# A change to a kernel

A Trainium2 kernel in raw Bass. Each change is traced through the code before it is run; then its result is given, and at the end why.

## The inputs

From the reference program:

~~~python
D_MODEL = 2048
BATCH = 1
SEQ = 256
DEPTH = 2
GRID_W = 64
HEAD_DIM = 128
A_HEADS = 8
A_KV_HEADS = 2
B_HEADS = 4
B_Q_LORA = 512
B_KV_LORA = 256
B_NOPE = 128
B_ROPE = 64
B_V = 128
C_HEADS = 4
WIN_ROWS = 8
WIN_COLS = 16
D_MIX = A_HEADS * HEAD_DIM + B_HEADS * B_V + C_HEADS * HEAD_DIM
Q_BLOCK = 128
ROPE_THETA = 10000.0
NORM_EPS = 1e-6
IN_SPLITS = (
    A_HEADS * HEAD_DIM,
    A_KV_HEADS * HEAD_DIM,
    A_KV_HEADS * HEAD_DIM,
    A_HEADS * HEAD_DIM,
    B_Q_LORA,
    B_KV_LORA,
    B_ROPE,
    B_HEADS * B_V,
    C_HEADS * HEAD_DIM,
    C_HEADS * HEAD_DIM,
    C_HEADS * HEAD_DIM,
    C_HEADS * HEAD_DIM,
)
D_IN = sum(IN_SPLITS)
DEPTH_2 = 1
MIX_WIDTH = D_MODEL
NSA_HEAD_DIM = 64
NSA_HEADS = (MIX_WIDTH // 2) // NSA_HEAD_DIM
NSA_KV_HEADS = max(1, NSA_HEADS // 4)
NSA_GROUP = NSA_HEADS // NSA_KV_HEADS
NSA_WIDTH = NSA_HEADS * NSA_HEAD_DIM
NSA_KV_WIDTH = NSA_KV_HEADS * NSA_HEAD_DIM
CMP_LEN = 32
CMP_STRIDE = 16
CMP_HIDDEN = 128
EPS = 1e-6
def setup_inputs(seed=0):
    out = dict(first_inputs(seed))
    for name, value in second_inputs(seed + 1).items():
        if name != "x":
            out[name + "_2"] = value
    return out
def setup_inputs(seed=0):
    import zlib
    import numpy as np
    out = dict(_drawn_inputs(seed))
    spreads = {}
    factors = {'b_q_norm': 2.673,
     'b_ada_2': 7.85,
     'g_norm_mix_2': 8.0,
     'g_norm_ffn_2': 26.553,
     'g_norm_final_2': 8.058,
     'cmp_pe_k_2': 8.0,
     'cmp_pe_v_2': 43.693,
     'cmp_k_w1_2': 3.299,
     'cmp_k_w2_2': 3.147,
     'g_nsa_out_2': 64.0,
     'g_ret_out_2': 8.0,
     'peer_u_2': 2.669}
    for name, (base, spread) in spreads.items():
        noise = np.random.default_rng([zlib.crc32(name.encode()), seed]).standard_normal(out[name].shape)
        drawn = base * np.exp(spread * noise) if base else spread * noise
        out[name] = __import__('jax').numpy.asarray(drawn.astype(out[name].dtype))
    for name, factor in factors.items():
        out[name] = (out[name] * factor).astype(out[name].dtype)
    return out
~~~

## The kernel

This version passes the check below. Parts that the changes do not touch are left out, as marked.

~~~python
from contextlib import ExitStack
import numpy as np
import concourse.bass as bass
from concourse import mybir
P = 128
F32 = mybir.dt.float32
F32R = mybir.dt.float32r
BF16 = mybir.dt.bfloat16
U32 = mybir.dt.uint32
ALU = mybir.AluOpType
ACT = mybir.ActivationFunctionType
AX = mybir.AxisListType.X
SEQ, DM = 256, 2048
T = SEQ // P
KD = DM // P
LAYERS = 2
HD = 128
# ... lines 18 to 20 left out
NSA_HEADS, NSA_D = 16, 64
CMP_LEN, CMP_STRIDE = 32, 16
NCMP = (SEQ - CMP_LEN) // CMP_STRIDE + 1
# ... lines 24 to 26 left out
MODS = 6
R = 4
UNIT = 2048
TM_G, FM_G, LAT_G, WO_G = 6, 6, 1, 4
LAYER_G = TM_G + FM_G + LAT_G + WO_G
TM2_G, FM2_G, CMP_G, WQ_G = 3, 10, 1, 4
G_TM2 = LAYERS * LAYER_G
G_FM2 = G_TM2 + TM2_G
G_CMP = G_FM2 + FM2_G
G_WO2 = G_CMP + CMP_G
G_WQ = G_WO2 + WO_G
G_EXP = G_WQ + WQ_G
PARTS = 4
PART = KEYS // PARTS
PART_G = PART // R
EXPERT_ORDER = ("U0", "U1", "V0", "U2", "V1", "U3", "V2", "V3")
G_OF = {name: G_EXP + i * PART_G for i, name in enumerate(EXPERT_ORDER)}
HALVED = "V2"
PASS_G = PART_G // 2
GROUPS = G_EXP + len(EXPERT_ORDER) * PART_G
BATCH = 8
# ... lines 48 to 50 left out
ADA_TM, ADA_FM, ADA_WO = 20, 20, 16
# ... lines 52 to 55 left out
A_WO2 = A_FM2 + ADA_FM2
assert A_WO2 + ADA_WO2 == ADA_UNITS
MOD_CUTS = (0, A_TM2 // 2, A_WO2 // 2, ADA_UNITS // 2)
A_Q, A_K, A_V, B_CQ, C_V, B_CKV, B_KR, TM_W = 0, 1024, 1280, 1536, 2048, 2560, 2816, 3072
# ... lines 60 to 100 left out
class Steps:
    def __init__(self, eng, sem):
        self.eng, self.sem, self.base, self.n = eng, sem, 0, 0
    def region(self, base):
        self.base, self.n = base, 0
    def __call__(self, ins):
        ins.then_inc(self.sem, 1)
# ... lines 108 to 114 stand in the diff
ACTS = WL + 2 * UNIT
GATE_PARTS = 3
TOKEN_COLS = 128
def block(nc, stream, ada, cond, small, const1, const2, decays, keys, nbr_bias, g_post, g_final, x, out):
# ... lines 119 to 121 left out
    def sem(name):
        return ctx.enter_context(nc.semaphore(name))
    with ctx:
        X = sb("X", [P, T, DM])
# ... lines 126 to 128 left out
        mod = sb("mod", [P, MODS * KD])
        mod_parts = sb("mod_parts", [P, ADA_UNITS])
        gsc = sb("gsc", [P, 2, KD])
        stat = sb("stat", [P, 384])
# ... lines 133 to 148 left out
        hh, hl = hhl[:, :, 0, :], hhl[:, :, 1, :]
        wh, wl = sb("wh", [P, 2, UNIT], F32R), sb("wl", [P, 2, UNIT], F32R)
        act_e = [sb("act0", [P, PART, SEQ]), sb("act1", [P, PART, SEQ])]
        ps = ctx.enter_context(nc.psum_tensor("ps", [P, 8, 512], F32))
        def area(at, *dims, buf=BIG):
            n = int(np.prod(dims))
            v = buf[:, at:at + n]
            if len(dims) == 1:
                return v
            names = "abcd"[:len(dims)]
            spec = "p (" + " ".join(names) + ") -> p " + " ".join(names)
            return v.rearrange(spec, **dict(zip(names, dims)))
# ... lines 161 to 166 left out
        Xn = area(ACTS, T, DM)
        hT = area(ACTS + 6144, KD, SEQ)
        Y = area(ACTS, T, DM)
        crow = area(256, 2, ADA_UNIT)
        PT = area(ACTS, T, TM_W)
        PF = area(ACTS + 6144, FM_C, SEQ)
        OT = PF[:, 0:KD, :]
# ... lines 174 to 186 left out
        gpost = area(ACTS + 6144 + KD * SEQ, DM)
        lsquares = area(ROT, T, 512)
# ... lines 189 to 199 left out
        OT2 = [PF2[:, NQ:NQ + 8, :], PF2[:, RG:RG + 8, :]]
# ... lines 201 to 238 left out
        ss2, rstd2 = stat[:, 0:2], stat[:, 2:4]
# ... lines 240 to 242 left out
        ms2 = stat[:, 140:142]
        gw = area(144, T, NGATE, buf=stat)
        cmx, crs = stat[:, 240:272], stat[:, 272:304]
# ... lines 246 to 251 stand in the diff
        a_ready = [sem(f"a_ready{s}") for s in range(2)]
        a_used = sem("a_used")
        loaded, cond_ready = sem("loaded"), sem("cond_ready")
# ... lines 255 to 265 stand in the diff
        qk_ready, tr_full, tr_done, lt_done = sem("qk_ready"), sem("tr_full"), sem("tr_done"), sem("lt_done")
        lat_done, qpe_ready, kpe_full, kpe_done = sem("lat_done"), sem("qpe_ready"), sem("kpe_full"), sem("kpe_done")
# ... lines 268 to 271 left out
        yrs_done = sem("yrs_done")
        pe_passed, pool_passed, dve_passed = sem("pe_passed"), sem("pool_passed"), sem("dve_passed")
# ... lines 274 to 284 left out
        g1_full = sem("g1_full")
# ... lines 286 to 289 left out
        hh_done, hl_done = sem("hh_done"), sem("hl_done")
        nh_done, nl_done = sem("nh_done"), sem("nl_done")
# ... lines 292 to 297 left out
        TM_N = TM_G + WO_G
        N_TM2 = LAYERS * TM_N
        N_WO2 = N_TM2 + TM2_G
        N_FM = LAYERS * FM_G * R
        N_WQ = N_FM + FM2_G * R
        N_U = N_WQ + WQ_G * R
# ... lines 304 to 306 left out
        def _(sp):
# ... lines 308 to 319 left out
            for t in range(T):
                sp.wait_ge(fin_ready, t + 1)
                sp.dma_start(out[0, t * P:(t + 1) * P, :], X[:, t, :]).then_inc(out_done, 16)
            sp.wait_ge(out_done, 16 * T)
        @blk.tensor
        def _(pe):
# ... lines 326 to 328 left out
            def settle():
                pe.sem_inc(pe_passed, 1)
            def keep_awake(n, bank):
                for _ in range(n):
# ... lines 333 to 341 stand in the diff
                        for kk in range(4):
                            w, k = slice(kk * 512, kk * 512 + cols), 4 * s + kk
                            first, end = k == 0, k == KD - 1
                            o = ps[:, 2 * pair + t, 0:cols]
                            mm(o, hh[:, k, tok], wh[:, s % 2, w], start=first, stop=False)
# ... lines 347 to 356 stand in the diff
                    last = mm(ps[:, 4 + c, 0:SEQ], wl[:, c % 2, w], hh[:, k, :], start=False, stop=(k == KD - 1),
                              skip_group_check=True)
                last.then_inc(unit_done, 1)
            def up_narrow(g, c, n):
# ... lines 361 to 363 left out
                for k in range(KD):
                    w = slice(k * P, (k + 1) * P)
                    mm(o, wh[:, c % 2, w], hh[:, k, :], start=(k == 0), stop=False)
# ... lines 367 to 392 stand in the diff
                    for c in range(R):
                        up(l * LAYER_G + i + TM_G, c, l * FM_C + i * R + c)
# ... lines 395 to 411 left out
                def scores(j):
                    i, pair = j // 2, 2 * (j % 2)
# ... lines 414 to 476 left out
                for j in range(ROUNDS):
                    i, pair, buf = j // 2, 2 * (j % 2), j % 2
# ... lines 479 to 498 left out
                                      start=(kt == 0), stop=(kt == 1))
# ... lines 500 to 514 stand in the diff
                    last = mm(ps[:, 4, t * NGATE:(t + 1) * NGATE], hT[:, k, t * P:(t + 1) * P],
                              c2("w_gate", KD, NGATE)[:, k, :], start=(k == 0), stop=(k == KD - 1))
# ... lines 517 to 521 left out
            pe.wait_ge(fm_free, N_WQ + R)
# ... lines 523 to 617 left out
            for kind in range(2):
# ... lines 619 to 622 left out
                for c in range(8):
                    for t in range(T):
                        src = (onsa[:, t * NSA_HEADS + 2 * c:t * NSA_HEADS + 2 * c + 2, :].rearrange("p a b -> p (a b)")
# ... lines 626 to 631 left out
            def gate_row(j, bank):
                for k in range(KD):
                    last = mm(ps[:, bank + k // 4, (k % 4) * P:(k % 4 + 1) * P],
                              mod[:, j * KD + k:j * KD + k + 1].to_broadcast([P, P]), ident, start=True, stop=True)
                return last
# ... lines 637 to 648 stand in the diff
                    at = (j % 4) * TOKEN_COLS
# ... lines 650 to 652 left out
            def up_quarter(q):
                g0, n0 = G_OF[f"U{q}"], N_U + q * PART
# ... lines 655 to 699 left out
            def down_halves(q):
                pe.wait_ge(g_used, (q + 1) * PART)
                pe.wait_ge(fm_free, N_U + PARTS * PART + R)
                for p in range(2):
                    g0, n0 = G_OF[HALVED] + p * PASS_G, (q + 1) * PART + p * PASS_G * R
# ... lines 705 to 707 left out
                    def slots(i, first, end):
                        for c in range(R):
                            batch(i * R + (n0 + c), c % 2, 4 * (c % 2) + 2 * (1 - p))
                            down_half_unit(i + g0, c, p, first and c == 0, end and c == R - 1)
                    slots(0, True, False)
# ... lines 713 to 722 stand in the diff
                for j in range(16):
# ... lines 724 to 744 left out
        def _(act):
# ... lines 746 to 767 stand in the diff
                    act.wait_ge(unit_done, g * R + (c - 1))
                return f(blocks(wh[:, c % 2, :], cols), blocks(ring[:, c, :], cols), ACT.Copy)
            def next_high(g, c, free=False, cols=512):
                high(g + (c + 1) // R, (c + 1) % R, free, cols).then_inc(hi_done, 1)
            def rows_slots(dst, g, col, pair, free=False, cols=512, after=512):
                for c in range(R):
                    next_high(g, c, free and c == 0, cols if c < R - 1 else after)
                rows_out(dst, g, col, pair, cols)
            def rows_out(dst, g, col, pair, cols=512):
                act.wait_ge(unit_done, g * R + R)
                f(dst[:, :, bass.ds(col, cols)], ps[:, 2 * pair:2 * pair + 2, 0:cols], ACT.Copy).then_inc(tm_free, 1)
# ... lines 779 to 786 left out
            def half_out(dst, g, c, chunk):
                act.wait_ge(unit_done, g * R + (c + 1))
                f(dst[:, chunk, :], ps[:, 4 + c, SEQ:2 * SEQ], ACT.Copy).then_inc(half_done, 1)
            def shape(dst, n, chunk, func):
                act.wait_ge(fm_free, n + (R + 1))
                act.sem_inc(act_passed, 1)
# ... lines 793 to 797 left out
            with act.Fori(0, LAYERS) as l:
# ... lines 799 to 812 stand in the diff
                for j in range(FM_C - 1):
# ... lines 814 to 820 left out
                for b in range(0, 5, 2):
                    act.wait_ge(tr_full, 8 * l + (b + 1))
                    f(qkT[:, 2 * b:2 * b + 2, :], ps[:, b, :], ACT.Copy).then_inc(tr_done, 1)
                def exps(j):
                    i, buf = j // 2, j % 2
                    act.wait_ge(nb_done, ROUNDS * l + (j + 1))
                    scale = {0: HD ** -0.5, 1: HD ** -0.5, 2: (HD + 64) ** -0.5, 3: 1.0}[i]
                    for h in range(2):
                        for t in range(T):
                            o = prob[buf][:, h, t, :]
                            src = o if i == 3 else ps[:, 2 * buf + h, t * SEQ:(t + 1) * SEQ]
                            last = f(o, src, ACT.Exp, scale=scale, bias=nb[:, buf, 2 * h + t:2 * h + t + 1],
                                     accum_out=rs[:, buf, 2 * h + t:2 * h + t + 1])
# ... lines 834 to 839 left out
                act.wait_ge(unit_done, gl * R + 3)
                f(knT, ps[:, 4:6, :], ACT.Copy).then_inc(lat_done, 1)
                act.wait_ge(unit_done, gl * R + 4)
                f(vB, ps[:, 6:8, :], ACT.Copy).then_inc(lat_done, 1)
                act.sem_inc(hi_done, R)
                for j in range(ROUNDS):
                    act.wait_ge(t_full, ROUNDS * l + (j + 1))
                    f(probT[j % 2], ps[:, 4:6, :], ACT.Copy).then_inc(pt_done, 1)
                    if j < ROUNDS - 2:
                        exps(j + 2)
# ... lines 850 to 870 stand in the diff
            f(gw, ps[:, 4, 0:T * NGATE], ACT.Sigmoid).then_inc(gw_done, 1)
# ... lines 872 to 896 left out
            def nexps(i):
                act.wait_ge(n_nb, i + 1)
                for t in range(T):
                    for r in range(4):
                        p = nprob[i % 2][:, r, 0:P] if t == 0 else nprob[i % 2][:, r, P:3 * P]
                        j = 4 * t + r
                        last = f(p, p, ACT.Exp, scale=NSA_D ** -0.5, bias=nb[:, i % 2, j:j + 1],
                                 accum_out=rs[:, i % 2, j:j + 1])
# ... lines 905 to 912 left out
            for i in range(2):
                act.wait_ge(n_pv, 8 + i + 1)
                src = ps[:, 4:6, :].rearrange("p b (r t e) -> p t (b r) e", r=2, t=T)
# ... lines 916 to 918 left out
            for c in range(8):
                act.wait_ge(ot_full, c // 2 + 1)
                f(OT2[0][:, c, :], ps[:, c // 2, (c % 2) * SEQ:(c % 2 + 1) * SEQ], ACT.Copy,
                  scale=c2("g_nsa")[:, c:c + 1]).then_inc(ot_done, 1)
# ... lines 923 to 935 stand in the diff
                f(stage_h[:, c % 2, :], act_e[q % 2][:, chunk, :], ACT.Copy).then_inc(hi_done, 1)
            def high_pair(g, c, chunk):
                high(g, c)
                f(pairs[c % 2][:, 0, :, :], act_e[0][:, bass.ds(chunk, 2), :], ACT.Copy).then_inc(hi_done, 1)
            def down_halves(q):
                for p in range(2):
                    g0 = G_OF[HALVED] + p * PASS_G
# ... lines 943 to 1039 left out
            for t in range(T):
                f(squares[:, t, :], X[:, t, :], ACT.Square, accum_out=ss2[:, t:t + 1]).then_inc(fss_done, 1)
        @blk.gpsimd
        def _(pool):
            steps = Steps(pool, pool_step)
            pl = nc.gpsimd
            def rsqrt(parts, mean, out_ap, signal):
                pool.sem_inc(pool_passed, 1)
                for o, src, n in parts:
                    steps(pl.tensor_scalar(o, src, 1.0 / n, EPS, ALU.mult, ALU.add))
# ... lines 1050 to 1056 stand in the diff
                    for h in range(2):
                        pool.wait_ge(a_used, (first + i) * 2 + (h + 1))
                        pool.sem_inc(pool_passed, 1)
                        pool.dma_start(aring[:, h, :], ada[first + i, h]).then_inc(a_ready[h], 16)
            pool.dma_start(area(C1, CONST1_W), const1).then_inc(c1_ready, 16)
            pool.wait_ge(loaded, 32)
            with pool.Fori(0, LAYERS) as l:
# ... lines 1064 to 1070 left out
                pool.wait_ge(unit_done, l * (LAYER_G * R) + (TM_G + FM_G) * R)
                pool.sem_inc(pool_passed, 1)
# ... lines 1073 to 1076 left out
                pl.tensor_tensor(nb8, nb8, c1("nbr")[:, None, :].to_broadcast([P, 8, SEQ]), ALU.add).then_inc(bias_masked, 1)
                pool.wait_ge(o_done, ROUNDS * (l + 1))
                pool.sem_inc(pool_passed, 1)
                pool.dma_start(gpost, g_post[l]).then_inc(gpost_ready, 16)
# ... lines 1081 to 1091 stand in the diff
            pool.dma_start(area(C2, CONST2_W), const2).then_inc(c2_ready, 16)
            pl.memset(kcz, 0.0).then_inc(zeroed, 1)
            rstd_of(LAYERS, sq_done, prs_done)
            modulation(A_TM2 // 2, ADA_TM2 + ADA_FM2)
            pool.wait_ge(unit_done, G_CMP * R)
            for w in range(2):
                pl.memset(cmp_in[w], 0.0).then_inc(zeroed, 1)
            pl.memset(kz, 0.0).then_inc(zeroed, 1)
# ... lines 1100 to 1102 left out
            pool.wait_ge(nss_done, 1)
            rsqrt([(hs, hs, NSA_D)], hs, cw, nrs_done)
# ... lines 1105 to 1111 stand in the diff
            rsqrt([(ms2, ss2, DM)], ms2, rstd2, frs_done)
        @blk.vector
        def _(dve):
            v = nc.vector
            st = Steps(dve, dve_step)
# ... lines 1117 to 1140 stand in the diff
                return tt(blocks(wl[:, c % 2, :], cols), blocks(ring[:, c, :], cols), blocks(wh[:, c % 2, :].bitcast(F32), cols),
                          ALU.subtract)
            def next_low(g, c, cols=512):
                low(g + (c + 1) // R, (c + 1) % R, cols).then_inc(lo_done, 1)
            def column_sum(dst, n, c, chunk):
                dve.wait_ge(half_done, n + 1)
                tt(dst[:, chunk, :], dst[:, chunk, :], ps[:, 4 + c, 0:SEQ], ALU.add).then_inc(fm_free, 1)
            def modulation(first, j):
                h = j % 2
                dve.wait_ge(a_ready[h], first * 16 + 16 * (j // 2 + 1))
                w = aring[:, h, :]
                stt(w, w, 1.0, crow[:, h, :], ALU.mult, ALU.mult,
                    accum_out=mod_parts[:, bass.ds(first * 2 + j, 1)]).then_inc(a_used, 1)
            def take_modulation(part):
                first, end = MOD_CUTS[part], MOD_CUTS[part + 1]
                cols = slice(first, end)
                pair = mod_parts[:, 2 * first:2 * end].rearrange("p (a b) -> p a b", b=2)
# ... lines 1158 to 1175 left out
            dve.wait_ge(loaded, 32)
            dve.sem_inc(tm_free, 2)
# ... lines 1178 to 1183 stand in the diff
                st.region(l * DVE_STEPS)
                st(v.tensor_copy(gcol, g_pre[:, l, :]))
# ... lines 1186 to 1189 left out
                for b in range(8):
                    dve.wait_ge(nh_done, l * 8 + (b + 1))
                    for k in (2 * b, 2 * b + 1):
# ... lines 1193 to 1205 stand in the diff
                        modulation(l_ada + (TM_G // 2 - 1) * R, j)
                def squares_of(t):
# ... lines 1208 to 1310 left out
                for j in range(ROUNDS):
                    if j < ROUNDS - 1:
                        normalise(j + 1)
                    else:
                        low(gl + LAT_G, 0).then_inc(lo_done, 1)
                    if j < ROUNDS - 2:
                        maxima(j + 2)
                    dve.wait_ge(pv_full, ROUNDS * l + (j + 1))
                    heads = slice(2 * j, 2 * j + 2)
# ... lines 1320 to 1336 stand in the diff
            take_modulation(0)
            dve.wait_ge(mod_done, 1)
            def scales(a, j):
# ... lines 1340 to 1348 stand in the diff
                    for h in (2 * c, 2 * c + 1):
# ... lines 1350 to 1365 left out
            for w, chunk in ((0, KC), (1, VC)):
                dve.wait_ge(zeroed, w + 2)
                for half in range(2):
                    rows = slice(half * 64, half * 64 + 64)
                    for gp in range(2):
                        for a in range(2):
                            src = PF2[rows, chunk + gp, :].rearrange("p (n b) -> p b n", b=16)[:, :, a:a + NCMP]
# ... lines 1373 to 1477 left out
            v.tensor_reduce(hs[:, 0:16], sq16, AX, ALU.add).then_inc(nss_done, 1)
            dve.wait_ge(nrs_done, 2)
            tt(yret, yret, cw[:, 0:16].unsqueeze(2).to_broadcast([P, 16, HD]), ALU.mult).then_inc(n_normed, 1)
            dve.wait_ge(shaped, LAYERS * GATE_CHUNKS + 8)
            for c in range(8):
                dve.wait_ge(ot_full, 4 + c // 2 + 1)
                stt(OT2[1][:, c, :], ps[:, 4 + c // 2, (c % 2) * SEQ:(c % 2 + 1) * SEQ], c2("g_ret")[:, c:c + 1],
# ... lines 1485 to 1514 stand in the diff
                    column_sum(qP, N_WQ + j - 1, (j - 1) % R, j - 1)
# ... lines 1516 to 1608 left out
            def halves(row):
                return row.rearrange("p t (a two) -> p t a two", two=2)
# ... lines 1611 to 1833 left out
    half = n // 2
# ... lines 1835 to 1909 left out
~~~

## The check

Each version is built for the chip and then run in the instruction-level simulator with its race detector on. The run must end, and the outputs must be finite and agree with the reference within bounds. A version can fail by a data race, a semaphore race, a deadlock, NaN or inf, wrong values, a read of memory that it has not written, or a refusal by the build. The simulator fills memory that was never written with NaN and refuses most reads of bytes that still belong to an earlier tile. The race detector takes semaphore waits and drains, with what follows from them, as order. Queue order serves between TensorE's matmuls and transposes, except in the row-tile case below; on another engine it does not order a compute instruction's write after an earlier compute instruction's read, whatever the distance. It also counts as data races, when nothing orders them, two engines on one PSUM bank and 32-partition quadrant, reads included; two matmuls from different row tiles of one tiling mode into one bank and quadrant; and two Pool instructions in which different Q7 cores both read or both write the same 16 partitions, the cores being counted from each operand's start partition. A wait on an engine's compute instruction covers its earlier compute instructions. Most reads of SBUF or PSUM bytes last written under another tensor's name are refused, padding included.

## Change 1, to the kernel above

~~~diff
--- before.py
+++ after.py
@@ -108,7 +108,7 @@
         self.n += 1
     def done(self):
         self.eng.wait_ge(self.sem, self.base + self.n)
-DVE_STEPS, POOL_STEPS = 60, 7
+DVE_STEPS, POOL_STEPS = 58, 8
 HH = 4672
 WH = HH + 2 * KD * SEQ
 WL = WH + 2 * UNIT
@@ -246,6 +246,8 @@
         cw = stat[:, 304:336]
         hs = stat[:, 336:368]
         ypart, yhalf = area(368, T, WO_G, buf=stat), area(376, T, 2, buf=stat)
+        xs = stat[:, 380:382]
+        grow = area(ACTS + 6144 + KD * SEQ, DM)
         gcol, glat = gsc[:, 0, :], gsc[:, 1, 0:6]
         w_ready = [sem(f"w_ready{s}") for s in range(R)]
         unit_done = sem("unit_done")
@@ -255,11 +257,12 @@
         c1_ready, bias_ready, gpost_ready = sem("c1_ready"), sem("bias_ready"), sem("gpost_ready")
         bias_masked = sem("bias_masked")
         c_ready = sem("c_ready")
-        x_done = sem("x_done")
+        x_done, x_half, xg_done, grow_done = sem("x_done"), sem("x_half"), sem("xg_done"), sem("grow_done")
+        ysq_done, ylast_sq, yg_done = sem("ysq_done"), sem("ylast_sq"), sem("yg_done")
         tm_free, fm_free = sem("tm_free"), sem("fm_free")
         half_done, shaped, act_passed = sem("half_done"), sem("shaped"), sem("act_passed")
         sq_done, prs_done, xn_done = sem("sq_done"), sem("prs_done"), sem("xn_done")
-        ht_full, ht_done = sem("ht_full"), sem("ht_done")
+        ht_full, ht_act, ht_dve = sem("ht_full"), sem("ht_act"), sem("ht_dve")
         mod_sum, mod_done = sem("mod_sum"), sem("mod_done")
         dve_step, pool_step = sem("dve_step"), sem("pool_step")
         qss_done, qrs_done = sem("qss_done"), sem("qrs_done")
@@ -333,9 +336,19 @@
                     mm(ps[:, bank, 0:P], ident, ident, start=True, stop=True)
             def split(g, c):
                 pe.wait_ge(lo_done, g * R + (c + 1))
-            def rows_group(g, n, pair, cols=512):
+            def operand_part(use, part):
+                pe.wait_ge(hl_done, use * 4 + (part + 1))
+                settle()
+            def norm_part(l, part):
+                pe.wait_ge(nl_done, l * 8 + 2 * (part + 1))
+                settle()
+            def rows_group(g, n, pair, cols=512, use=None, layer=None):
                 pe.wait_ge(tm_free, n + 1)
                 for s in range(R):
+                    if use is not None:
+                        operand_part(use, s)
+                    if layer is not None:
+                        norm_part(layer, s)
                     split(g, s)
                     for t in range(T):
                         tok = slice(t * P, (t + 1) * P)
@@ -347,10 +360,12 @@
                             mm(o, hh[:, k, tok], wl[:, s % 2, w], start=False, stop=False)
                             last = mm(o, hl[:, k, tok], wh[:, s % 2, w], start=False, stop=end)
                     last.then_inc(unit_done, 1)
-            def up(g, c, n):
+            def up(g, c, n, use=None):
                 pe.wait_ge(fm_free, n + 1)
                 split(g, c)
                 for k in range(KD):
+                    if use is not None and k % 4 == 0:
+                        operand_part(use, k // 4)
                     w = slice(k * P, (k + 1) * P)
                     mm(ps[:, 4 + c, :], wh[:, c % 2, w], hhl[:, k, :, :].rearrange("p a b -> p (a b)"), start=(k == 0), stop=False,
                        skip_group_check=True)
@@ -367,26 +382,21 @@
                     mm(o, wh[:, c % 2, w], hl[:, k, :], start=False, stop=False)
                     last = mm(o, wl[:, c % 2, w], hh[:, k, :], start=False, stop=(k == KD - 1))
                 last.then_inc(unit_done, 1)
-            def prenorm(i):
-                pe.wait_ge(xn_done, T * (i + 1))
+            def prenorm(i, first=0):
                 for b in range(8):
+                    if b % 2 == 0:
+                        pe.wait_ge(xn_done, i * 8 + (b + 2))
                     for kk in range(2):
                         k = 2 * b + kk
                         for t in range(T):
-                            last = pe.transpose(ps[:, b, kk * SEQ + t * P:kk * SEQ + (t + 1) * P],
+                            last = pe.transpose(ps[:, (b + first) % 8, kk * SEQ + t * P:kk * SEQ + (t + 1) * P],
                                                 Xn[:, t, k * P:(k + 1) * P], ident)
                     last.then_inc(ht_full, 1)
-            def operand(use):
-                pe.wait_ge(hl_done, use * 2 + 2)
-                settle()
             pe.wait_ge(loaded, 32)
             with pe.Fori(0, LAYERS) as l:
                 prenorm(l)
-                pe.wait_ge(nl_done, l * 8 + 8)
-                settle()
-                with pe.Fori(0, TM_G // 2 - 1) as i:
-                    for p in range(2):
-                        rows_group(l * LAYER_G + i * 2 + p, l * TM_N + i * 2 + p, p)
+                for i in range(TM_G - 2):
+                    rows_group(l * LAYER_G + i, l * TM_N + i, i % 2, layer=None if i else l)
                 for p, cols in ((0, 512), (1, TM_END)):
                     rows_group(l * LAYER_G + (TM_G - 2 + p), l * TM_N + (TM_G - 2 + p), p, cols)
                 with pe.Fori(0, FM_G) as i:
@@ -500,15 +510,12 @@
                     last.then_inc(pv_full, 1)
                 keep_awake(14, 4)
                 pe.wait_ge(o_done, ROUNDS * (l + 1))
-                operand(l)
-                with pe.Fori(0, WO_G // 2) as i:
-                    for p in range(2):
-                        rows_group(l * LAYER_G + i * 2 + (TM_G + FM_G + LAT_G + p), l * TM_N + i * 2 + (TM_G + p), p)
-                keep_awake(64, 7)
+                for i in range(WO_G):
+                    rows_group(l * LAYER_G + (TM_G + FM_G + LAT_G + i), l * TM_N + (TM_G + i), i % 2, use=None if i else l)
+                keep_awake(40, 7)
             prenorm(LAYERS)
-            operand(LAYERS)
             for i in range(TM2_G):
-                rows_group(G_TM2 + i, N_TM2 + i, i % 2)
+                rows_group(G_TM2 + i, N_TM2 + i, i % 2, use=None if i else LAYERS)
             pe.wait_ge(c2_ready, 16)
             for t in range(T):
                 for k in range(KD):
@@ -637,12 +644,11 @@
             pe.wait_ge(mod_done, 2)
             gate_row(2, 4).then_inc(g1_full, 1)
             keep_awake(9, 0)
-            operand(LAYERS + 1)
             for i in range(WO_G):
-                rows_group(G_WO2 + i, N_WO2 + i, i % 2)
+                rows_group(G_WO2 + i, N_WO2 + i, i % 2, use=None if i else LAYERS + 1)
             pe.wait_ge(tm_free, N_WO2 + WO_G + 1)
-            keep_awake(54, 0)
-            prenorm(LAYERS + 1)
+            keep_awake(24, 0)
+            prenorm(LAYERS + 1, 4)
             def batch(n, b, bank):
                 pe.wait_ge(hot_done, n + 1)
                 for j in range(BATCH):
@@ -713,10 +719,8 @@
                     with pe.Fori(1, PASS_G - 1) as i:
                         slots(i, False, False)
                     slots(PASS_G - 1, False, True)
-            operand(LAYERS + 2)
-            with pe.Fori(0, WQ_G) as i:
-                for c in range(R):
-                    up(i + G_WQ, c, i * R + (N_WQ + c))
+            for j in range(WQ_G * R):
+                up(G_WQ + j // R, j % R, N_WQ + j, use=None if j else LAYERS + 2)
             pe.wait_ge(fm_free, N_U + R)
             pe.wait_ge(keys_ready, 16)
             for t in range(T):
@@ -746,22 +750,28 @@
             def f(o, i, func, **kw):
                 return nc.scalar.activation(o, i, func, **kw)
             def square_sums(i):
-                for t in range(T):
-                    act.wait_ge(x_done, T * i + (t + 1))
-                    f(Xn[:, t, :], X[:, t, :], ACT.Square, accum_out=ss2[:, t:t + 1]).then_inc(sq_done, 1)
-            def prenorm(i, scale, shift):
-                square_sums(i)
-                for b in range(1, 8, 2):
+                act.wait_ge(x_done, T * i + 1)
+                f(Xn[:, 0, :], X[:, 0, :], ACT.Square, accum_out=ss2[:, 0:1]).then_inc(sq_done, 1)
+                for half in range(2):
+                    act.wait_ge(x_half if half == 0 else x_done, i + 1 if half == 0 else T * i + 2)
+                    cols = slice(half * (DM // 2), (half + 1) * (DM // 2))
+                    f(Xn[:, 1, cols], X[:, 1, cols], ACT.Square, accum_out=xs[:, half:half + 1]).then_inc(sq_done, 1)
+            def prenorm(i, use, scale, shift, first=0):
+                for part in range(4):
+                    b = 2 * part + 1
                     act.wait_ge(ht_full, 8 * i + (b + 1))
                     for kk in range(2):
                         k = 2 * b + kk
-                        f(hT[:, k, :], ps[:, b, kk * SEQ:(kk + 1) * SEQ], ACT.Identity, scale=scale(k),
-                          bias=shift(k)).then_inc(ht_done, 1)
-            def halves(src):
-                return [src[:, 0:8, :], src[:, 8:16, :]]
+                        f(hT[:, k, :], ps[:, (b + first) % 8, kk * SEQ:(kk + 1) * SEQ], ACT.Identity, scale=scale(k),
+                          bias=shift(k)).then_inc(ht_act, 1)
+                    act.wait_ge(ht_act, KD * (use - LAYERS) // 4 + 2 * (part + 1))
+                    act.wait_ge(ht_dve, KD * (use - LAYERS) // 4 + 2 * (part + 1))
+                    f(hh[:, 4 * part:4 * part + 4, :], hT[:, 4 * part:4 * part + 4, :], ACT.Copy).then_inc(hh_done, 1)
+            def quarters(src):
+                return [src[:, 4 * part:4 * part + 4, :] for part in range(4)]
             def high_operand(parts):
-                for half in range(2):
-                    f(hh[:, half * 8:half * 8 + 8, :], parts[half], ACT.Copy).then_inc(hh_done, 1)
+                for part in range(4):
+                    f(hh[:, 4 * part:4 * part + 4, :], parts[part], ACT.Copy).then_inc(hh_done, 1)
             def high(g, c, free=False, cols=512):
                 act.wait_ge(w_ready[c], 16 * (g + 1))
                 if not free:
@@ -799,14 +809,16 @@
                 square_sums(l)
                 for b in range(8):
                     act.wait_ge(ht_full, l * 8 + (b + 1))
+                    if b == 4:
+                        next_high(l * LAYER_G, 0, True)
                     for k in (2 * b, 2 * b + 1):
                         ins = f(hh[:, k, :], ps[:, b, (k % 2) * SEQ:(k % 2 + 1) * SEQ], ACT.Copy, scale=gcol[:, k:k + 1])
                     ins.then_inc(nh_done, 1)
-                for p in range(2):
-                    rows_slots(PT, l * LAYER_G + p, p * 512, p, free=p == 0)
-                with act.Fori(1, TM_G // 2 - 1) as i:
-                    for p in range(2):
-                        rows_slots(PT, l * LAYER_G + i * 2 + p, i * 1024 + p * 512, p)
+                for c in range(1, R):
+                    next_high(l * LAYER_G, c)
+                rows_out(PT, l * LAYER_G, 0, 0)
+                for i in range(1, TM_G - 2):
+                    rows_slots(PT, l * LAYER_G + i, i * 512, i % 2)
                 g = l * LAYER_G + (TM_G - 2)
                 rows_slots(PT, g, (TM_G - 2) * 512, 0, after=TM_END)
                 rows_slots(PT, g + 1, (TM_G - 1) * 512, 1, cols=TM_END)
@@ -850,21 +862,26 @@
                 gw0 = l * LAYER_G + (TM_G + FM_G + LAT_G)
                 high(gw0, 0).then_inc(hi_done, 1)
                 act.wait_ge(o_done, ROUNDS * (l + 1))
-                high_operand(halves(OT))
+                high_operand(quarters(OT))
                 for i in range(WO_G):
                     g = l * LAYER_G + (TM_G + FM_G + LAT_G + i)
                     for c in range(R):
                         next_high(g, c)
-                    act.wait_ge(unit_done, g * R + R)
-                    pair = ps[:, 2 * (i % 2):2 * (i % 2) + 2, :]
-                    f(Y[:, :, i * 512:(i + 1) * 512], pair, ACT.Copy)
-                    for t in range(T):
-                        last = f(lsquares[:, t, 0:512], pair[:, t, :], ACT.Square, accum_out=ypart[:, t, i:i + 1])
-                    last.then_inc(tm_free, 1)
+                        if i and c < T:
+                            act.wait_ge(tm_free, l * TM_N + (TM_G + i + 2))
+                            f(lsquares[:, c, 0:512], Y[:, c, (i - 1) * 512:i * 512], ACT.Square,
+                              accum_out=ypart[:, c, i - 1:i]).then_inc(ysq_done, 1)
+                    if i < WO_G - 1:
+                        rows_out(Y, g, i * 512, i % 2)
+                act.wait_ge(unit_done, g * R + R)
+                for t in range(T):
+                    if t:
+                        act.wait_ge(yg_done, 5 * l + 4)
+                    f(lsquares[:, t, 0:512], ps[:, 2 + t, :], ACT.Square,
+                      accum_out=ypart[:, t, WO_G - 1:WO_G]).then_inc(tm_free if t else ylast_sq, 1)
+            square_sums(LAYERS)
             act.wait_ge(gsc_done, 1)
-            prenorm(LAYERS, lambda k: gsc[:, 0, k:k + 1], lambda k: mod[:, k:k + 1])
-            act.wait_ge(ht_done, KD)
-            high_operand(halves(hT))
+            prenorm(LAYERS, LAYERS, lambda k: gsc[:, 0, k:k + 1], lambda k: mod[:, k:k + 1])
             for i in range(TM2_G):
                 rows_slots(PT2, G_TM2 + i, i * 512, i % 2)
             act.wait_ge(gates_full, 1)
@@ -923,13 +940,27 @@
             act.wait_ge(n_normed, 2)
             high(G_WO2, 0).then_inc(hi_done, 1)
             act.wait_ge(ot_done, 16)
-            high_operand(OT2)
+            high_operand([OT2[0][:, 0:4, :], OT2[0][:, 4:8, :], OT2[1][:, 0:4, :], OT2[1][:, 4:8, :]])
             for i in range(WO_G):
-                rows_slots(Y, G_WO2 + i, i * 512, i % 2)
+                for c in range(R):
+                    next_high(G_WO2 + i, c)
+                    if i == 0 and c == 0:
+                        act.wait_ge(g1_full, 1)
+                        act.wait_ge(hl_done, (LAYERS + 2) * 4)
+                        f(grow.rearrange("p (a b) -> p a b", a=4), ps[:, 4:8, :], ACT.Copy).then_inc(grow_done, 1)
+                    if i and c >= R - T:
+                        t = c - (R - T)
+                        act.wait_ge(xg_done, i)
+                        f(lsquares[:, t, 0:512], X[:, t, (i - 1) * 512:i * 512], ACT.Square,
+                          accum_out=ypart[:, t, i - 1:i]).then_inc(sq_done, 1)
+                if i < WO_G - 1:
+                    rows_out(Y, G_WO2 + i, i * 512, i % 2)
+            act.wait_ge(x_done, T * (LAYERS + 2))
+            for t in range(T):
+                f(Xn[:, t, (WO_G - 1) * 512:DM], X[:, t, (WO_G - 1) * 512:DM], ACT.Square,
+                  accum_out=ypart[:, t, WO_G - 1:WO_G]).then_inc(sq_done, 1)
             act.wait_ge(gsc_done, 2)
-            prenorm(LAYERS + 1, lambda k: gsc[:, 1, k:k + 1], lambda k: mod[:, 3 * KD + k:3 * KD + k + 1])
-            act.wait_ge(ht_done, KD * 2)
-            high_operand(halves(hT))
+            prenorm(LAYERS + 1, LAYERS + 2, lambda k: gsc[:, 1, k:k + 1], lambda k: mod[:, 3 * KD + k:3 * KD + k + 1], 4)
             def high_v(g, c, q):
                 high(g, c)
                 chunk = (g - G_OF[f"V{q}"]) * R + c
@@ -1050,7 +1081,16 @@
                 steps.done()
                 pl.tensor_tensor(out_ap, mean, power[:, 0:mean.shape[-1]], ALU.pow).then_inc(signal, 1)
             def rstd_of(i, wait_sem, signal):
-                pool.wait_ge(wait_sem, T * (i + 1))
+                pool.wait_ge(wait_sem, 3 * (i + 1))
+                pool.sem_inc(pool_passed, 1)
+                steps(pl.tensor_tensor(ss2[:, 1:2], xs[:, 0:1], xs[:, 1:2], ALU.add))
+                steps.done()
+                rsqrt([(ms2, ss2, DM)], ms2, rstd2, signal)
+            def group_squares(signal):
+                steps(pl.tensor_tensor(yhalf, ypart[:, :, 0:2], ypart[:, :, 2:4], ALU.add))
+                steps.done()
+                steps(pl.tensor_tensor(ss2, yhalf[:, :, 0], yhalf[:, :, 1], ALU.add))
+                steps.done()
                 rsqrt([(ms2, ss2, DM)], ms2, rstd2, signal)
             def modulation(first, n):
                 with pool.Fori(0, n // 2) as i:
@@ -1081,11 +1121,7 @@
                 modulation(l * (ADA_LAYER // 2) + (ADA_TM + ADA_FM) // 2, ADA_WO)
                 pool.wait_ge(tm_free, l * TM_N + (TM_N + 2))
                 pool.sem_inc(pool_passed, 1)
-                steps(pl.tensor_tensor(yhalf, ypart[:, :, 0:2], ypart[:, :, 2:4], ALU.add))
-                steps.done()
-                steps(pl.tensor_tensor(ss2, yhalf[:, :, 0], yhalf[:, :, 1], ALU.add))
-                steps.done()
-                rsqrt([(ms2, ss2, DM)], ms2, rstd2, yrs_done)
+                group_squares(yrs_done)
                 assert steps.n == POOL_STEPS, steps.n
             steps.region(LAYERS * POOL_STEPS)
             pool.wait_ge(x_done, T * (LAYERS + 1))
@@ -1105,7 +1141,9 @@
             pool.wait_ge(nss_done, 2)
             rsqrt([(hs[:, 0:16], hs[:, 0:16], HD)], hs[:, 0:16], cw[:, 0:16], nrs_done)
             modulation(A_WO2 // 2, ADA_WO2)
-            rstd_of(LAYERS + 1, sq_done, prs_done)
+            pool.wait_ge(sq_done, 3 * (LAYERS + 1) + T * WO_G)
+            pool.sem_inc(pool_passed, 1)
+            group_squares(prs_done)
             pool.wait_ge(a_used, ADA_UNITS + 2)
             pool.dma_start(side, keys).then_inc(keys_ready, 16)
             pool.wait_ge(fss_done, T)
@@ -1117,24 +1155,37 @@
             tt, ts, stt = v.tensor_tensor, v.tensor_scalar, v.scalar_tensor_tensor
             def normed(i):
                 dve.wait_ge(prs_done, i + 1)
-                for t in range(T):
-                    ts(Xn[:, t, :], X[:, t, :], rstd2[:, t:t + 1], None, ALU.mult).then_inc(xn_done, 1)
-            def prenorm(i, scale, shift):
+                for block in range(4):
+                    cols = slice(block * 512, (block + 1) * 512)
+                    for t in range(T):
+                        ts(Xn[:, t, cols], X[:, t, cols], rstd2[:, t:t + 1], None, ALU.mult).then_inc(xn_done, 1)
+            def prenorm(i, use, scale, shift, first=0):
                 normed(i)
-                for b in range(0, 8, 2):
+                def shifted(part):
+                    b = 2 * part
                     dve.wait_ge(ht_full, 8 * i + (b + 1))
                     for kk in range(2):
                         k = 2 * b + kk
-                        o, src = hT[:, k, :], ps[:, b, kk * SEQ:(kk + 1) * SEQ]
-                        ts(o, src, scale(k), shift(k), ALU.mult, ALU.add).then_inc(ht_done, 1)
-            def halves(src):
-                return [src[:, 0:8, :], src[:, 8:16, :]]
+                        o, src = hT[:, k, :], ps[:, (b + first) % 8, kk * SEQ:(kk + 1) * SEQ]
+                        ts(o, src, scale(k), shift(k), ALU.mult, ALU.add).then_inc(ht_dve, 1)
+                parts = quarters(hT)
+                shifted(0)
+                for part in range(4):
+                    if part < 3:
+                        shifted(part + 1)
+                    low_part(parts[part], use, part)
+                dve.wait_ge(hl_done, use * 4 + 4)
+                dve.sem_inc(dve_passed, 1)
+            def quarters(src):
+                return [src[:, 4 * part:4 * part + 4, :] for part in range(4)]
+            def low_part(src, use, part):
+                k = slice(4 * part, 4 * part + 4)
+                dve.wait_ge(hh_done, use * 4 + (part + 1))
+                tt(hl[:, k, :], src, hh[:, k, :].bitcast(F32), ALU.subtract).then_inc(hl_done, 1)
             def low_operand(parts, use):
-                for half in range(2):
-                    k = slice(half * 8, half * 8 + 8)
-                    dve.wait_ge(hh_done, use * 2 + (half + 1))
-                    tt(hl[:, k, :], parts[half], hh[:, k, :].bitcast(F32), ALU.subtract).then_inc(hl_done, 1)
-                dve.wait_ge(hl_done, use * 2 + 2)
+                for part in range(4):
+                    low_part(parts[part], use, part)
+                dve.wait_ge(hl_done, use * 4 + 4)
                 dve.sem_inc(dve_passed, 1)
             def low(g, c, cols=512):
                 dve.wait_ge(hi_done, g * R + (c + 1))
@@ -1178,6 +1229,7 @@
             dve.sem_inc(fm_free, 4)
             dve.sem_inc(a_used, 2)
             dve.sem_inc(x_done, 2)
+            dve.sem_inc(x_half, 1)
             dve.wait_ge(c_ready, 1)
             dve.wait_ge(c1_ready, 16)
             with dve.Fori(0, LAYERS) as l:
@@ -1193,13 +1245,15 @@
                         ins = stt(hl[:, k, :], ps[:, b, (k % 2) * SEQ:(k % 2 + 1) * SEQ], gcol[:, k:k + 1],
                                   hh[:, k, :].bitcast(F32), ALU.mult, ALU.subtract)
                     ins.then_inc(nl_done, 1)
+                    if b == 3:
+                        next_low(l * LAYER_G, 0)
                 dve.wait_ge(nl_done, l * 8 + 8)
                 dve.sem_inc(dve_passed, 1)
                 l_ada = l * (ADA_LAYER // 2)
-                with dve.Fori(0, TM_G // 2 - 1) as i:
-                    for j in range(2 * R):
-                        next_low(l * LAYER_G + i * 2 + j // R, j % R)
-                        modulation(l_ada + i * R, j)
+                for j in range((TM_G - 2) * R):
+                    if j:
+                        next_low(l * LAYER_G + j // R, j % R)
+                    modulation(l_ada, j)
                 for j in range(2 * R):
                     next_low(l * LAYER_G + (TM_G - 2 + j // R), j % R, TM_END if R - 1 <= j < 2 * R - 1 else 512)
                     if j < R:
@@ -1320,17 +1374,32 @@
                     tt(OT[:, heads, :].rearrange("p h k -> p (h k)"), ps[:, 6 + j % 2, :],
                        PF[:, heads, :].rearrange("p h k -> p (h k)"), ALU.mult).then_inc(o_done, 1)
                 dve.wait_ge(o_done, ROUNDS * (l + 1))
-                low_operand(halves(OT), l)
-                with dve.Fori(0, WO_G // 2) as i:
-                    for j in range(2 * R):
-                        next_low(l * LAYER_G + i * 2 + (TM_G + FM_G + LAT_G + j // R), j % R)
-                        modulation(l_ada + i * R + (ADA_TM + ADA_FM) // 2, j)
+                low_operand(quarters(OT), l)
+                g0 = l * LAYER_G + (TM_G + FM_G + LAT_G)
+                def columns(group):
+                    return slice(group * 512, (group + 1) * 512)
+                for j in range(WO_G * R):
+                    next_low(g0 + j // R, j % R)
+                    modulation(l_ada + (ADA_TM + ADA_FM) // 2, j)
+                    i, c = j // R, j % R
+                    if i and c == R - 2:
+                        if i == 1:
+                            dve.wait_ge(gpost_ready, 16 * l + 16)
+                        dve.wait_ge(ysq_done, 2 * (3 * l + i))
+                        w = columns(i - 1)
+                        tt(Y[:, :, w], Y[:, :, w], gpost[:, w].unsqueeze(1).to_broadcast([P, T, 512]), ALU.mult).then_inc(yg_done, 1)
+                w = columns(WO_G - 1)
+                dve.wait_ge(unit_done, (g0 + WO_G) * R)
+                tt(Y[:, 1, w], ps[:, 3, :], gpost[:, w], ALU.mult).then_inc(yg_done, 1)
+                dve.wait_ge(ylast_sq, l + 1)
+                tt(Y[:, 0, w], ps[:, 2, :], gpost[:, w], ALU.mult).then_inc(yg_done, 1)
                 dve.wait_ge(yrs_done, l + 1)
-                dve.wait_ge(gpost_ready, 16 * l + 16)
-                for t in range(T):
-                    st(stt(Y[:, t, :], Y[:, t, :], rstd2[:, t:t + 1], gpost, ALU.mult, ALU.mult))
-                    st.done()
-                    tt(X[:, t, :], X[:, t, :], Y[:, t, :], ALU.add).then_inc(x_done, 1)
+                dve.wait_ge(yg_done, 5 * l + 5)
+                dve.sem_inc(dve_passed, 1)
+                stt(X[:, 0, :], Y[:, 0, :], rstd2[:, 0:1], X[:, 0, :], ALU.mult, ALU.add).then_inc(x_done, 1)
+                for half in range(2):
+                    w = slice(half * (DM // 2), (half + 1) * (DM // 2))
+                    stt(X[:, 1, w], Y[:, 1, w], rstd2[:, 1:2], X[:, 1, w], ALU.mult, ALU.add).then_inc(x_done if half else x_half, 1)
                 dve.wait_ge(x_done, T * l + 2 * T)
                 assert st.n == DVE_STEPS, st.n
             st.region(LAYERS * DVE_STEPS)
@@ -1340,9 +1409,7 @@
                 stt(gsc[:, a, :], mod[:, j * KD:(j + 1) * KD], 1.0, g_pre[:, LAYERS + a, :], ALU.add, ALU.mult).then_inc(gsc_done, 1)
                 dve.wait_ge(gsc_done, a + 1)
             scales(0, 1)
-            prenorm(LAYERS, lambda k: gsc[:, 0, k:k + 1], lambda k: mod[:, k:k + 1])
-            dve.wait_ge(ht_done, KD)
-            low_operand(halves(hT), LAYERS)
+            prenorm(LAYERS, LAYERS, lambda k: gsc[:, 0, k:k + 1], lambda k: mod[:, k:k + 1])
             with dve.Fori(0, TM2_G) as i:
                 for c in range(R):
                     next_low(i + G_TM2, c)
@@ -1485,30 +1552,34 @@
                     PF2[:, RG + c, :], ALU.mult, ALU.mult).then_inc(ot_done, 1)
             low(G_WO2, 0).then_inc(lo_done, 1)
             dve.wait_ge(ot_done, 16)
-            low_operand(OT2, LAYERS + 1)
-            with dve.Fori(0, WO_G // 2) as i:
-                for j in range(2 * R):
-                    next_low(i * 2 + (G_WO2 + j // R), j % R)
-                    modulation(i * R + A_WO2 // 2, j)
+            low_operand([OT2[0][:, 0:4, :], OT2[0][:, 4:8, :], OT2[1][:, 0:4, :], OT2[1][:, 4:8, :]], LAYERS + 1)
+            for j in range(WO_G * R):
+                next_low(G_WO2 + j // R, j % R)
+                modulation(A_WO2 // 2, j)
+                i, c = j // R, j % R
+                if i and c == 1:
+                    w = slice((i - 1) * 512, i * 512)
+                    dve.wait_ge(tm_free, N_WO2 + i + 2)
+                    dve.wait_ge(grow_done, 1)
+                    st(tt(Y[:, :, w], Y[:, :, w], grow[:, w].unsqueeze(1).to_broadcast([P, T, 512]), ALU.mult))
+                    st.done()
+                    tt(X[:, :, w], X[:, :, w], Y[:, :, w], ALU.add).then_inc(xg_done, 1)
+            w = slice((WO_G - 1) * 512, DM)
+            dve.wait_ge(unit_done, (G_WO2 + WO_G) * R)
+            for t in range(T):
+                st(tt(Y[:, t, w], ps[:, 2 + t, :], grow[:, w], ALU.mult))
+            st.done()
+            tt(X[:, :, w], X[:, :, w], Y[:, :, w], ALU.add).then_inc(x_done, T)
             take_modulation(2)
             dve.wait_ge(mod_done, 3)
             scales(1, 4)
-            dve.wait_ge(tm_free, N_WO2 + WO_G + 2)
-            dve.wait_ge(g1_full, 1)
-            row = ps[:, 4:8, :].rearrange("p a b -> p (a b)")
-            for t in range(T):
-                st(tt(Y[:, t, :], Y[:, t, :], row, ALU.mult))
-                st.done()
-                tt(X[:, t, :], X[:, t, :], Y[:, t, :], ALU.add).then_inc(x_done, 1)
             dve.wait_ge(x_done, T * (LAYERS + 2))
-            prenorm(LAYERS + 1, lambda k: gsc[:, 1, k:k + 1], lambda k: mod[:, 3 * KD + k:3 * KD + k + 1])
+            prenorm(LAYERS + 1, LAYERS + 2, lambda k: gsc[:, 1, k:k + 1], lambda k: mod[:, 3 * KD + k:3 * KD + k + 1], 4)
             def low_v(g, c, q):
                 low(g, c)
                 chunk = (g - G_OF[f"V{q}"]) * R + c
                 tt(stage_l[:, c % 2, :], act_e[q % 2][:, chunk, :], stage_h[:, c % 2, :].bitcast(F32),
                    ALU.subtract).then_inc(lo_done, 1)
-            dve.wait_ge(ht_done, KD * 2)
-            low_operand(halves(hT), LAYERS + 2)
             for j in range(WQ_G * R):
                 next_low(G_WQ + j // R, j % R)
                 if j:
~~~

### Trace

1. Hunks in order.
- DVE_STEPS 60→58, POOL_STEPS 7→8.
- `xs` = stat 380:382; `grow` shares gpost's bytes, BIG ACTS+10240..12288.
- New semaphores x_half, xg_done, grow_done, ysq_done, ylast_sq, yg_done; ht_done becomes ht_act and ht_dve.
- PE: rows_group and up wait per quarter of the operand; prenorm waits per 512 columns and may rotate banks; TM loops are unrolled; keep_awake is shorter.
- Act: split square sums, interleaved hh production, early next_high, Y squares from SBUF, a grow copy, X squares per column block.
- Pool: three sums per norm, group_squares.
- DVE: norm in eight pieces, hl quarters, gpost multiply inside the WO loop, WO2 residual per block.

2. Space and step counts. ypart is 368..376, yhalf 376..380, xs 380..382, inside 384. The layer's DVE loses two `st(stt(...))`: 60−2=58. The Pool's rstd_of gains one step: 8. Both agree with the asserts.

3. Does x_done/x_half pair up? Initially x_done=2 and x_half=1. Layer l adds two and one. square_sums(0) waits 1,1,2; (1) waits 3,2,4; (2) waits 5,3,6. Each is the exact count after its writer. Act then writes Xn, which aliases Y: Xn[:,0] after the X[:,0] stt that reads Y[:,0], and Xn[:,1,half] after that half's stt. No overlap is left unordered.

4. Sums. sq_done gives 3 per norm: 3, 6, 9, and rstd_of waits 3*(i+1). WO2 adds 3*2 inside the loop and 2 after it: 17, and the Pool waits 3*3+8=17. prs_done reaches 4, and normed(3) waits 4. For the norms that signal prs_done, `rstd2` is rewritten only after sq_done, which follows an x_done no earlier than its last DVE readers.

5. Layer start. normed gives 8 xn_done; PE at b=0 waits 8i+2, at b=6 8i+8. Blocks b, b+1 hold k 2b..2b+3, which is one 512-column block. rows_group 0 at s=0 waits nl_done 8l+2. May it write banks 0,1 while others read them? nl_done 2 means DVE finished with banks 0 and 1, and each DVE read followed nh_done of the same bank. Safe; group 1 touches banks 2,3 only after nl_done 8l+8 at s=3.

6. Early weight slot. Act at b=4 calls `next_high(l*LAYER_G, 0, True)`, which writes wh slot 1 with no unit_done wait. ht_full is already waited, and it covers every earlier PE instruction, so the old slot reader is finished. DVE's next_low after b=3 waits hi_done g*R+2. Act reaches b=4 on PE's transposes alone, all issued before rows_group, so no cycle. The j loop skips j=0, keeping lo_done's count.

7. prenorm(LAYERS). ht_act and ht_dve each get 8; part waits are 2,4,6,8. hh_done is 8 before it, 12 after it, 16 after OT2, 20 after the last norm; low_part waits use*4+part+1 (use=2: 9..12; use=4: 17..20). DVE runs shifted(0), shifted(1), then waits for hh part 0, which needs only ht_dve 2. No cycle. Act waits on its own ht_act, so reading back hT is ordered.

8. Layer WO. The tm_free total per layer is 6+3+1=10, matching TM_N. Act squares group i−1 after tm_free 10l+8+i, its own rows_out. DVE at i=1, c=2 waits ysq_done 2(3l+1), both squares, before changing Y in place; i=3 waits 2(3l+3). Act issues these at c=0,1 and DVE's next_low at c=2 is served afterwards, so progress holds.

9. Last WO group, banks 2,3. Act squares bank 2 while DVE multiplies bank 3. Then Act waits yg_done 5l+4 (three in the loop plus bank 3) for bank 3, and DVE waits ylast_sq l+1 for bank 2. The engines never share a bank. PE's keep_awake is in bank 7. DVE reads bank 2 possibly after tm_free, but the next writer of bank 2 is prenorm, behind xn_done from DVE. The squares use unscaled values, as before; (Y·gpost)·rstd+X equals the old result up to rounding.

10. Does grow destroy live OT2 data? Act waits g1_full and hl_done (LAYERS+2)*4=16, the last quarter of use 3, so both splits of OT2 are complete. gate_row fills banks 4..7 and Act copies four banks of 512. Next writer of banks 4..7 is prenorm after DVE's normed. Whether the left-out PF2 offsets reach grow does not matter once OT2 is read.

11. WO2 residual. DVE at group i, c=1 waits tm_free 23+i+2: 2 initial, 23 earlier groups, i outs. Exact. It then increments xg_done; Act waits for it at c=2, after next_high(i,2). That high needs unit_done of slot 1, whose low DVE has already issued. No cycle. lsquares writes at ROT, whose other tenants are in left-out lines; consumers feeding ot_done are complete. A retained reader there cannot be judged.

12. End of WO2. Outs number three, so tm_free stops at 28; PE waits N_WO2+WO_G+1=28. keep_awake writes bank 0, freed by the i=2 out, while DVE reads banks 2,3 after unit_done. x_done goes 6→8 by `then_inc(x_done, T)`. Is an increment of 2 legal on a compute instruction? The Trainium skill (Trainium Kernel Development and Optimization) says compute semaphores increment by 1. It describes a convention, with no encoding limit stated; the printed `sem_inc(..., R)` is a sequencer operation and is no proof. This stays a residual build risk. Act's final squares write Xn block 3 after x_done 8, when Y is dead. Left-out later waits on tm_free are unseen.

13. prenorm(LAYERS+1, 4). Block b uses bank (b+4)%8 on PE, Act and DVE alike. up(j=0) writes bank 4 after hl_done 17, which implies banks 4,5 were read; banks 5..7 come after hl_done 20. The rotation matches the unit's bank.

14. Operands. The three-dimensional tt with a broadcast row is SBUF only; DVE PSUM reads have one PSUM input each; the Pool's sums touch only stat. The modulation indices: first*16+16(j//2+1) with j up to 15 equals the old split form.

15. Weighing. No printed wait misses its count and no bank is shared. The riskiest new access is the Act copy into grow over dead PF2 bytes, closed by `act.wait_ge(hl_done, (LAYERS + 2) * 4)`. Residual doubts are the increment of T and the unseen ROT tenants and tm_free users. The forecast is that the version passes.

Verdict before the run: it passes the check (chance of passing: 77 in 100).

### Result

The version passed the check. It also gave the right result on a Trainium2 chip.

## Why change 1 passed

A near version failed with a semaphore race:

~~~text
SemaphoreRace: Activation (I-7743) waits for semaphore $131 ht_done >= 4, which can be met by DVE (I-11126) (incremented it to 1), DVE (I-11127) (incremented it to 2), Activation (I-7740) (incremented it to 3), Activation (I-7741) (incremented it to 4) and also by DVE (I-11126) (incremented it to 1), DVE (I-11127) (incremented it to 2), DVE (I-11129) (incremented it to 5), DVE (I-11130) (incremented it to 6): on hardware the wait may pass after either.
~~~

From that version to this one (the hunks that bear on the fault; 7 others are left out):

~~~diff
--- before.py
+++ after.py
@@ -263,5 +263,5 @@
         half_done, shaped, act_passed = sem("half_done"), sem("shaped"), sem("act_passed")
         sq_done, prs_done, xn_done = sem("sq_done"), sem("prs_done"), sem("xn_done")
-        ht_full, ht_done = sem("ht_full"), sem("ht_done")
+        ht_full, ht_act, ht_dve = sem("ht_full"), sem("ht_act"), sem("ht_dve")
         mod_sum, mod_done = sem("mod_sum"), sem("mod_done")
         dve_step, pool_step = sem("dve_step"), sem("pool_step")
@@ -763,7 +763,8 @@
                     for kk in range(2):
                         k = 2 * b + kk
-                        f(hT[:, k, :], ps[:, b, kk * SEQ:(kk + 1) * SEQ], ACT.Identity, scale=scale(k),
-                          bias=shift(k)).then_inc(ht_done, 1)
-                    act.wait_ge(ht_done, KD * (use - LAYERS) // 2 + 4 * (part + 1))
+                        f(hT[:, k, :], ps[:, (b + first) % 8, kk * SEQ:(kk + 1) * SEQ], ACT.Identity, scale=scale(k),
+                          bias=shift(k)).then_inc(ht_act, 1)
+                    act.wait_ge(ht_act, KD * (use - LAYERS) // 4 + 2 * (part + 1))
+                    act.wait_ge(ht_dve, KD * (use - LAYERS) // 4 + 2 * (part + 1))
                     f(hh[:, 4 * part:4 * part + 4, :], hT[:, 4 * part:4 * part + 4, :], ACT.Copy).then_inc(hh_done, 1)
             def quarters(src):
@@ -1166,6 +1167,6 @@
                     for kk in range(2):
                         k = 2 * b + kk
-                        o, src = hT[:, k, :], ps[:, b, kk * SEQ:(kk + 1) * SEQ]
-                        ts(o, src, scale(k), shift(k), ALU.mult, ALU.add).then_inc(ht_done, 1)
+                        o, src = hT[:, k, :], ps[:, (b + first) % 8, kk * SEQ:(kk + 1) * SEQ]
+                        ts(o, src, scale(k), shift(k), ALU.mult, ALU.add).then_inc(ht_dve, 1)
                 parts = quarters(hT)
                 shifted(0)
~~~

The easiest break is the handover of hT quarters to Act's `ACT.Copy` into hh. Each quarter has two chunks shifted by Act and two by DVE, and DVE does not stay level with Act: it runs `shifted(0)` and then `shifted(1)` before `low_part` waits for hh.

In the near version both engines incremented `ht_done`. The message names the result: Act's wait for 4 can be met by DVE's two and Act's two (I-11126, I-11127, I-7740, I-7741), or by four DVE increments (I-11126, I-11127, I-11129, I-11130). The second set leaves Act's own chunks 2 and 3 of the quarter uncovered.

Here Act increments `ht_act` and DVE `ht_dve`. The line `act.wait_ge(ht_dve, KD * (use - LAYERS) // 4 + 2 * (part + 1))` and its twin on `ht_act` wait for 2, 4, 6, 8, and with use 4 for 10, 12, 14, 16. Each count has one source that increments in order, so only one set can meet it. The rule is that a wait must not be reachable with an increment that it did not count, unless that increment is ordered after the wait or after the increments that the wait counted; the message shows the breach.

The same diff rotates banks by 4. With `(b + first) % 8`, `up` for slot 0 writes bank 4 after hl_done 17, when blocks 0 and 1 in banks 4 and 5 have been read. Unrotated, bank 4 would hold block 4, still unread. The near version's printed lines are unrotated, but its message names only the semaphore race, so its run does not show this case.

The trace in hindsight. Step 7 carries the handover: its counts 2, 4, 6, 8 for ht_act and ht_dve are right, but it argues only against a cycle and reading back. It never says that each semaphore has a single incrementing engine, which is the fact that matters. Step 13 closes the bank rotation correctly.

Step 15 ranks the grow copy as riskiest; its count of 16 is right, but the near run points to the hT handover.

The result settles step 12's doubt: `then_inc(x_done, T)`, an increment of 2, builds and runs on the chip, although the Trainium skill's overview says that compute semaphores increment by 1. Steps 11 and 12 left ROT's other tenants and later tm_free waits open on left-out lines; the pass shows no fault there.

To carry over. When a join of two engines' work is cut into parts and one engine may run a part ahead, check whether the shared semaphore's partial count can be reached by that engine alone. Give each producer its own semaphore and wait on both.
